# A change to a kernel

A Trainium2 kernel in Tile. Each change is traced through the code before it is run; then its result is given, and at the end why.

## The inputs

From the reference program:

~~~python
D_MODEL = 1024
BATCH = 1
SEQ = 256
DEPTH = 2
GRID_W = 64
CTX_LEN = 256
HEAD_DIM = 64
MIX_WIDTH = 1024
N_MOD = 9
FFN_HIDDEN = 2816
NORM_EPS = 1e-6
FOURIER_GROUPS = 4
FOURIER_WIDTH = FOURIER_GROUPS * HEAD_DIM
GLA_HEADS = 6
GLA_DK = 64
GLA_DV = 128
GLA_GATE_RANK = 16
GLA_TAU = 16.0
GLA_CHUNK = 64
CONV_GROUPS = 4
CONV_WIDTH = CONV_GROUPS * HEAD_DIM
CONV_TAPS = 3
DIFF_HEADS = 6
DIFF_DV = 2 * HEAD_DIM
Q_BLOCK = 128
ROPE_THETA = 10000.0
ROPE_AXIS_DIM = HEAD_DIM // 2
N_EVEN = (DEPTH + 1) // 2
N_ODD = DEPTH // 2
EVEN_SPLITS = (FOURIER_WIDTH, GLA_HEADS * GLA_DK, GLA_HEADS * GLA_DK, GLA_HEADS * GLA_DV, GLA_HEADS * GLA_DV, GLA_GATE_RANK, GLA_GATE_RANK)
EVEN_IN = sum(EVEN_SPLITS)
ODD_SPLITS = (CONV_WIDTH, CONV_WIDTH, CONV_WIDTH, DIFF_HEADS * 2 * HEAD_DIM, DIFF_HEADS * 2 * HEAD_DIM, DIFF_HEADS * DIFF_DV)
ODD_IN = sum(ODD_SPLITS)
N_MIXERS = 2
RET_QK_DIM = 256
RET_HEADS = D_MODEL // RET_QK_DIM
RET_V_DIM = 2 * RET_QK_DIM
RET_CHUNK = 128
def setup_inputs(seed=0):
    out = dict(first_inputs(seed))
    for name, value in second_inputs(seed + 1).items():
        if name != "x":
            out[name + "_2"] = value
    return out
def setup_inputs(seed=0):
    import zlib
    import numpy as np
    out = dict(_drawn_inputs(seed))
    spreads = {}
    factors = {'ada_b': 2.928,
     'norm_ffn1': 4.454,
     'norm_ffn2': 4.954,
     'gla_gate_b': 6.765,
     'gla_norm': 5.666,
     'conv_b': 187.438,
     'lambda_q1': 8.0,
     'lambda_k1': 8.0,
     'lambda_q2': 3.47,
     'diff_norm': 25.463,
     'rel_bias_2': 5.267}
    for name, (base, spread) in spreads.items():
        noise = np.random.default_rng([zlib.crc32(name.encode()), seed]).standard_normal(out[name].shape)
        drawn = base * np.exp(spread * noise) if base else spread * noise
        out[name] = jnp.asarray(drawn.astype(out[name].dtype))
    for name, factor in factors.items():
        out[name] = (out[name] * factor).astype(out[name].dtype)
    return out
~~~

## The kernel

This version passes the check below. Parts that the changes do not touch are left out, as marked.

~~~python
import math
from contextlib import ExitStack
import numpy as np
import concourse.bass as bass
import concourse.tile as tile
from concourse import mybir
from concourse.masks import make_identity
F32 = mybir.dt.float32
F32R = mybir.dt.float32r
BF16 = mybir.dt.bfloat16
I32 = mybir.dt.int32
AF = mybir.ActivationFunctionType
# ... lines 13 to 16 left out
P = 128
T = 256
T2 = 512
KD = 8
# ... lines 21 to 30 left out
def _build(ctx, tc, nc, A, out):
    ctx.enter_context(tc.manual_schedule())
    cp = ctx.enter_context(tc.tile_pool(name="cp", bufs=1))
    wp = ctx.enter_context(tc.tile_pool(name="wp", bufs=3))
    tp = ctx.enter_context(tc.tile_pool(name="tp", bufs=2))
# ... lines 36 to 38 left out
    V, S, G, PE = nc.vector, nc.scalar, nc.gpsimd, nc.tensor
    def pa(name):
        return psA.tile([P, T2], F32, tag="mm", name=name)
    def pb(name):
        return psB.tile([P, T2], F32, tag="sm", name=name)
    def act(out, in_, func=AF.Copy, **kw):
        S.activation(out=out, in_=in_, func=func, **kw)
    def tt(out, a, b, op):
        V.tensor_tensor(out=out, in0=a, in1=b, op=op)
    def gtt(out, a, b, op):
        G.tensor_tensor(out=out, in0=a, in1=b, op=op)
    def stt(out, a, s, b, op0, op1, **kw):
        V.scalar_tensor_tensor(out=out, in0=a, scalar=s, in1=b, op0=op0, op1=op1, **kw)
    def ts(out, a, s1, s2, op0, op1=None):
        if op1 is None:
            V.tensor_scalar(out=out, in0=a, scalar1=s1, scalar2=None, op0=op0)
        else:
            V.tensor_scalar(out=out, in0=a, scalar1=s1, scalar2=s2, op0=op0, op1=op1)
    K = {"clk": 0.0}
# ... lines 58 to 68 stand in the diff
                bg.remove(self)
# ... lines 70 to 75 stand in the diff
                j.step()
    def settle(jobs):
        jobs = [j for j in jobs if j.live]
        while jobs:
            for j in jobs:
                j.step()
            jobs = [j for j in jobs if j.live]
    def mm(out, lhsT, rhs, start=True, stop=True):
        PE.matmul(out, lhsT, rhs, start=start, stop=stop)
        n = out.shape[-1]
        K["clk"] += max(n, 256) / 2400.0 if lhsT.dtype == F32R else max(4 * n, 512) / 2400.0
# ... lines 87 to 90 left out
    def split(hi, lo, src):
        act(hi, src)
        tt(lo, src, hi.bitcast(F32), ALU.subtract)
# ... lines 94 to 98 left out
    zhi = cp.tile([P, KD, T2], F32R, name="zhi")
    zlo = cp.tile([P, KD, T2], F32R, name="zlo")
# ... lines 101 to 121 left out
    plan = []
    def plan_k(first, n):
        for i in range(n):
            plan.append((A["wk"][first + i], 2048))
    def plan_out(i, order):
        for d, hh in order:
            plan.append((A["wo"][i, d, hh], 1408))
    whole = [(d, hh) for d in range(KD) for hh in range(2)]
    def plan_ffn_halves(first, i):
        for hh in range(2):
# ... lines 132 to 137 stand in the diff
    plan_k(80, 12 + 4)
    plan_k(96, NF)
    plan_out(3, whole)
    plan_k(118, 24)
    for d in range(KD):
        plan.append((A["wr"][d], 2048))
# ... lines 144 to 148 left out
    RAW, SPL = 2, 3
    W = {"raw": {}, "spl": {}, "dma": 0, "split": 0, "use": 0, "freed": 0}
    def w_dma():
        i = W["dma"]
        ap, n = plan[i]
        t = wp.tile([P, 2048], F32, tag="raw", name=f"raw{i}", bufs=RAW)
        nc.sync.dma_start(out=t[:, 0:n], in_=ap)
        W["raw"][i] = t
        W["dma"] += 1
    def w_split():
        i = W["split"]
        n = plan[i][1]
        t = W["raw"].pop(i)
        hi = wp.tile([P, 2048], F32R, tag="whi", name=f"whi{i}", bufs=SPL)
        lo = wp.tile([P, 2048], F32R, tag="wlo", name=f"wlo{i}", bufs=SPL)
        split(hi[:, 0:n], lo[:, 0:n], t[:, 0:n])
        W["spl"][i] = (hi, lo)
        W["split"] += 1
    def pump():
        while W["dma"] < min(len(plan), W["split"] + RAW):
            w_dma()
        while W["split"] < min(len(plan), W["freed"] + SPL):
            w_split()
            while W["dma"] < min(len(plan), W["split"] + RAW):
                w_dma()
    class Chunk:
        def __init__(self, i, cols):
            hi, lo = W["spl"].pop(i)
# ... lines 177 to 179 left out
    def wget(cols=256, ahead=True):
        if ahead:
            pump()
        i = W["use"]
        if i >= W["split"]:
            pump()
        W["use"] += 1
        return Chunk(i, cols)
    def wfree():
        W["freed"] += 1
    mod = [cp.tile([P, 2, 72], F32, name=f"mod{l}") for l in range(2)]
    amul = cp.tile([P, 2, 3, 2, KD], F32, name="amul")
    ghalf = cp.tile([P, 2, 2, 2, KD], F32, name="ghalf")
    def mcol(l, c, s, j):
        return mod[l][:, c, s * 8 + j: s * 8 + j + 1]
    def acol(l, n, c, j):
        return amul[:, l, n, c, j:j + 1]
    units = [(l, s, j) for l in range(2) for s in range(2 if l == 0 else 0, 9) for j in range(8)]
    M = {"pos": 0, "fetched": 0}
# ... lines 199 to 204 stand in the diff
    def mod_steps(pool, n, last):
        for _ in range(n):
            i = M["pos"]
            if i >= last:
                return
            while M["fetched"] < min(last, i + 3):
# ... lines 211 to 221 left out
                V.tensor_tensor_reduce(out=jk, in0=t, in1=M["cc"][:, c], scale=1.0, scalar=0.0,
                                       op0=ALU.mult, op1=ALU.add, accum_out=mcol(l, c, s, j))
# ... lines 224 to 234 left out
    SEG = {0: slice(0, T), 1: slice(T, T2)}
    ALL = slice(0, T2)
    LAT = slice(0, T)
    def rstd(srcs, scale, eps):
        n = len(srcs)
        st = pb("stat")
        for i, group in enumerate(srcs):
            for q, a in enumerate(group):
                mm(st[:, i:i + 1], a, ones[:, 0:1], q == 0, q == len(group) - 1)
        ms = tp.tile([P, 8], F32, tag="ms", name="ms")
        ts(ms[:, 0:n], st[:, 0:n], scale, eps, ALU.mult, ALU.add)
        r = tp.tile([P, 8], F32, tag="rs", name="rs")
        gtt(r[:, 0:n], ms[:, 0:n], mhalf[:, 0:n], ALU.pow)
        return r
    def bcast(r, n):
        rb = pb("rb")
# ... lines 251 to 256 stand in the diff
            self.acc = tp.tile([P, T2], F32, tag="acc", name="acc", bufs=1)
            self.last = tp.tile([P, T2], F32, tag="sq7", name="sq7", bufs=1)
            self.jobs = {}
            self.apply = apply or self.modulated
        def add(self, j, sl):
            n = sl.stop - sl.start
            if j == 0:
                act(self.acc[:, sl], h[:, j, sl], AF.Square)
            elif j < 7:
                q = tp.tile([P, T2], F32, tag="sq", name="sq")
                act(q[:, 0:n], h[:, j, sl], AF.Square)
                if j < 6:
                    gtt(self.acc[:, sl], self.acc[:, sl], q[:, 0:n], ALU.add)
                else:
                    tt(self.acc[:, sl], self.acc[:, sl], q[:, 0:n], ALU.add)
            else:
                act(self.last[:, sl], h[:, j, sl], AF.Square)
                for c in range(2):
                    if SEG[c].start >= sl.start and SEG[c].stop <= sl.stop:
                        self.jobs[c] = Job(self.chain(c), 1.4)
        def chain(self, c):
            o = c * T
            r = rstd([[self.acc[:, o + i * P:o + (i + 1) * P], self.last[:, o + i * P:o + (i + 1) * P]] for i in range(2)],
# ... lines 280 to 292 stand in the diff
    def feat(ps, w, t, sl, yhi=None, ylo=None, ks=range(KD), first=True, last=True):
        yhi, ylo = (zhi, zlo) if yhi is None else (yhi, ylo)
        ks = list(ks)
        for k in ks:
            mm3(ps[:, sl], w.hi[:, k, t * P:(t + 1) * P], w.lo[:, k, t * P:(t + 1) * P],
                yhi[:, k, sl], ylo[:, k, sl], first and k == ks[0], last and k == ks[-1])
            tick()
    def tok(ps, w, q):
        for k in range(KD):
            mm3(ps, zhi[:, k, q * P:(q + 1) * P], zlo[:, k, q * P:(q + 1) * P], w.hi[:, k], w.lo[:, k], k == 0, k == KD - 1)
            tick()
    def f_item(ps, w, t, sl):
        n = ps[:, sl]
        return lambda k: (n, (w.hi[:, k, t * P:(t + 1) * P], zhi[:, k, sl]), (w.lo[:, k, t * P:(t + 1) * P], zhi[:, k, sl]),
                          (w.hi[:, k, t * P:(t + 1) * P], zlo[:, k, sl]))
# ... lines 308 to 310 left out
    def kouter(items, k0=0, k1=KD):
# ... lines 312 to 328 left out
    def ffn512(l, which, norm, nxt, side, begin=None):
        pss = begin() if begin else None
        with tc.tile_pool(name="fp", bufs=2) as fp, tc.tile_pool(name="ap", bufs=1) as ap:
            for hh in range(2):
# ... lines 333 to 335 left out
                if hh == 0:
                    if pss is None:
                        ws = [wget(ahead=False), wget(ahead=False)]
                        pss = [(pa("pg"), pa("pu")) for _ in ws]
# ... lines 340 to 348 left out
                while f < HF:
                    w = wget()
                    pg, pu = pa("pg"), pa("pu")
# ... lines 352 to 357 left out
                def drain(ps, j, c):
                    stt(h[:, j, SEG[c]], ps[:, SEG[c]], ghalf[:, l, which, c, j:j + 1], h[:, j, SEG[c]], ALU.mult, ALU.add)
                for j in range(KD - 1 if hh else KD):
                    w = wget(P)
                    ps = pa("po")
                    feat(ps, w, 0, ALL, ghi, glo, range(HF))
                    wfree()
                    for c in range(2):
                        drain(ps, j, c)
                    if hh:
                        nxt.add(j, ALL)
# ... lines 369 to 376 stand in the diff
                    wfree()
    def ffn256(begin, drain):
        with tc.tile_pool(name="fp", bufs=2) as fp:
            ghi = fp.tile([P, NF, T], F32R, tag="ghi", name="ghi", bufs=1)
            glo = fp.tile([P, NF, T], F32R, tag="glo", name="glo", bufs=1)
            ws = [wget(ahead=False), wget(ahead=False)]
            pss = [(pa("pg"), pa("pu")) for _ in ws]
            begin()
            kouter([f_item(pss[i][t], ws[i], t, LAT) for i in range(2) for t in range(2)])
            for f in range(NF):
                if f >= 2:
                    w = wget()
                    pg, pu = pa("pg"), pa("pu")
                    feat(pg, w, 0, LAT)
                    feat(pu, w, 1, LAT)
                else:
                    pg, pu = pss[f]
                wfree()
                gate_tile(fp, pg, pu, ghi, glo, f, LAT)
            for j in range(KD):
                ps = pa("po")
                for hh in range(2):
                    w = wget(P)
                    feat(ps, w, 0, LAT, ghi[:, hh * HF:(hh + 1) * HF], glo[:, hh * HF:(hh + 1) * HF], range(HF), hh == 0, hh == 1)
                    wfree()
                drain(j, ps)
    def even_mixer(norm):
        ep = ectx.enter_context(tc.tile_pool(name="ep", bufs=1))
        Lt = ep.tile([P, GLA_H, T2], F32, tag="L", name="Lt")
        Mt = ep.tile([P, GLA_H, T2], F32, tag="M", name="Mt")
# ... lines 407 to 417 stand in the diff
        nc.gpsimd.dma_start(out=scm, in_=A["smask"])
        attm = [[ep.tile([P, 4, P], F32, tag=f"attm{c}{d}", name=f"attm{c}{d}") for d in range(2)] for c in range(2)]
        for c in range(2):
            for d in range(2):
# ... lines 422 to 436 stand in the diff
        for c in range(2):
            for q in range(2):
                act(vt[:, 2 * c + q, 0:T], pv[c][q][:, LAT])
        def gates():
            yield 0.5
            for hd in range(GLA_H):
                pl = pb("pl")
                mm(pl, gw[:, hd], zg)
# ... lines 445 to 447 left out
                yield 0.6
            for hd in range(GLA_H):
                act(Lt[:, hd], Lt[:, hd], AF.Ln, bias=1.0)
                tt(Mt[:, hd], Mt[:, hd], Lt[:, hd], ALU.subtract)
                V.tensor_tensor_scan(out=Lt[0:64, hd], data0=scm[0:64], data1=Mt[0:64, hd], initial=0.0, op0=ALU.mult, op1=ALU.add)
# ... lines 453 to 460 stand in the diff
            for e in range(2):
                hd = 2 * p + e
                eb = ep.tile([P, T2], F32, tag="eb", name="eb", bufs=2)
                enb = ep.tile([P, T2], F32, tag="enb", name="enb", bufs=2)
# ... lines 465 to 467 left out
                for d in range(2):
                    dst = slice(64 * d, 64 * d + 64)
                    stt(qd[dst, e], pq[src], 0.125, eb[dst], ALU.mult, ALU.mult)
                    tt(kd[dst, e], pk[src], enb[dst], ALU.mult)
# ... lines 472 to 477 left out
            jobs = [None, None]
            def unit(c):
                sl = SEG[c]
# ... lines 481 to 500 left out
                kwT = ep.tile([P, 4, P], F32, tag="kwT", name="kwT", bufs=2)
# ... lines 502 to 521 left out
                po = pb("o")
                for e in range(2):
                    hd = 2 * p + e
                    for q in range(2):
# ... lines 526 to 528 left out
                        mm(o, vl, attm[c][1][:, 2 * e + q], False, False)
                        for n in (2 * q, 2 * q + 1):
                            mm(po[:, e * T + n * 64:e * T + (n + 1) * 64], Sn[c][:, e, n],
                               qd[:, e, c * T + n * 64:c * T + (n + 1) * 64], False, n == 2 * q + 1)
                og = ep.tile([P, T2], F32, tag="og", name="og", bufs=1)
                act(og, po, AF.Copy, scale=gla_g)
                sq = ep.tile([P, T2], F32, tag="sqo", name="sqo", bufs=1)
                act(sq, po, AF.Square)
                yield 1.6
                r = rstd([[sq[:, i * P:(i + 1) * P]] for i in range(4)], 1.0 / 128, 1e-6)
# ... lines 539 to 544 stand in the diff
        job = None
        for p in range(3):
            if p > 0:
                wv = wget()
                for t2 in range(2):
                    ps = pa("pv")
                    for q in range(2):
# ... lines 552 to 568 stand in the diff
                ps = pa("zr")
                feat(ps, w, t, ALL)
                hd = 2 * i + t
                sz = ep.tile([P, T2], F32, tag="eb", name="sz", bufs=2)
                act(sz, ps, AF.Silu)
                if i == 2:
# ... lines 575 to 580 stand in the diff
        nc.gpsimd.dma_start(out=cs, in_=A["f_cs"])
        ct = ep.tile([P, 2, 2, T], F32, tag="kd", name="ct")
        nc.gpsimd.dma_start(out=ct, in_=A["f_ct"])
        for t in range(2):
            ps = pa("pf")
            feat(ps, w, t, ALL)
            act(zf[:, t], ps)
        wfree()
        for hd in range(GLA_H):
            split(zhi[:, 2 + hd], zlo[:, 2 + hd], Yt[:, hd])
# ... lines 591 to 603 left out
    def odd_mixer(norm):
# ... lines 605 to 619 left out
        def rope(ps, hi, lo):
            xs = op.tile([P, T], F32, tag="xs", name="xs")
            act(xs, ps)
            sw = op.tile([P, T], F32, tag="sw", name="sw")
            V.stream_shuffle(sw, xs, [(i + 16) % 32 for i in range(32)])
            t1 = op.tile([P, T], F32, tag="t1", name="t1")
            gtt(t1, xs, ropc[:, 0], ALU.mult)
            tt(sw, sw, ropc[:, 1], ALU.mult)
            tt(sw, sw, t1, ALU.add)
            split(hi, lo, sw)
        def attn(hd, khi, klo, qhi, qlo, i):
            for qt in range(2):
                pss = []
                sm = op.tile([P, 8], F32, tag="smx", name="smx", bufs=4)
                for s in range(2):
                    r = slice(64 * s, 64 * s + 64)
                    ps = pb("sc")
                    qs = slice(qt * P, (qt + 1) * P)
                    mm3(ps, qhi[r, i, qs], qlo[r, i, qs], khi[r, i], klo[r, i], True, True)
                    V.tensor_reduce(out=sm[:, s:s + 1], in_=ps, axis=AX.X, op=ALU.max)
                    pss.append(ps)
                ts(sm[:, 2:4], sm[:, 0:2], -0.125, None, ALU.mult)
                es = []
                for s in range(2):
# ... lines 644 to 655 stand in the diff
                aT = op.tile([P, 4, P], F32, tag="aT", name="aT")
                act(aT, pt)
                if qt == 0:
                    po = pb("oo")
                yield 1.0
                for kt in range(4):
                    mm(po[:, qt * P:(qt + 1) * P], vt[:, kt, hd * P:(hd + 1) * P], aT[:, kt], kt == 0, kt == 3)
            og = op.tile([P, T], F32, tag="og", name="og")
            act(og, po[:, LAT], AF.Copy, scale=dg)
# ... lines 665 to 669 left out
            rb = bcast(r, 2)
# ... lines 671 to 674 left out
        job = None
        for i in range(3):
# ... lines 677 to 681 left out
            if i == 0:
                pv = [[pa("pv"), pa("pv")], [pb("pv"), pb("pv")]]
                for c in range(2):
                    norm.finish(c)
                    kouter([f_item(pk[t], wk, t, SEG[c]) for t in range(2)] +
                           [t_item(pv[c][q][:, LAT], wv, 2 * c + q) for q in range(2)])
                for c in range(2):
                    for q in range(2):
                        act(vt[:, 2 * c + q, 0:T], pv[c][q][:, LAT])
                wfree()
                wfree()
            else:
# ... lines 694 to 699 stand in the diff
            if i > 0:
                for c in range(2):
                    ps = pa("pv")
                    for q in range(2):
# ... lines 704 to 717 stand in the diff
        yhi, ylo = zhi[:, :, T:T2], zlo[:, :, T:T2]
        zc = op.tile([P, 2, T], F32, tag="zc", name="zc", bufs=1)
        w = wget()
        for t in range(2):
            ps = pa("pc")
            feat(ps, w, t, LAT)
            act(zc[:, t], ps[:, LAT])
        wfree()
        u = op.tile([P, 2, T + 2], F32, tag="u", name="u", bufs=1)
        G.memset(u[:, :, 0:1], 0.0)
# ... lines 728 to 753 left out
    def retention(begin):
# ... lines 755 to 762 left out
        def rope(dst, a, b):
            c, s = rt[:, 0], rt[:, 1]
            t = rp.tile([P, 2, T], F32, tag="rtmp", name="rtmp")
            tt(dst[:, 0], a, c, ALU.mult)
            tt(t[:, 0], b, s, ALU.mult)
            tt(dst[:, 1], a, s, ALU.mult)
            tt(t[:, 1], b, c, ALU.mult)
            tt(dst[:, 0], dst[:, 0], t[:, 0], ALU.subtract)
            tt(dst[:, 1], dst[:, 1], t[:, 1], ALU.add)
        def head(hd, qr, kr, v, sg):
# ... lines 773 to 783 left out
            for b in range(2):
                py = pb("y")
                for e in range(2):
                    vs = slice((2 * b + e) * P, (2 * b + e + 1) * P)
# ... lines 788 to 796 left out
            rb = bcast(r, 2)
# ... lines 798 to 802 left out
        job = None
        for hd in range(4):
            qk = []
            ws = [wget(ahead=hd > 0), wget(ahead=hd > 0)]
            if hd == 0:
                pss = [[pa("pqk"), pa("pqk")] for _ in range(2)]
                begin()
                kouter([f_item(pss[i][t], ws[i], t, LAT) for i in range(2) for t in range(2)])
            for i in range(2):
                if hd > 0:
                    ps = pa("pqk")
                    for t in range(2):
                        feat(ps[:, t * T:(t + 1) * T], ws[i], t, LAT)
                wfree()
                d = rp.tile([P, 2, T], F32, tag=f"qr{i}", name=f"qr{i}")
                if hd > 0:
                    rope(d, ps[:, 0:T], ps[:, T:T2])
                else:
                    rope(d, pss[i][0][:, LAT], pss[i][1][:, LAT])
                qk.append(d)
            v = rp.tile([P, 2, T2], F32, tag="rv", name="rv")
# ... lines 824 to 834 stand in the diff
                ts(v[:, q], v[:, q], vs[:, q, 3:4], None, ALU.subtract)
            sg = rp.tile([P, 4, T], F32, tag="rsg", name="rsg")
            for i in range(2):
                w = wget()
                for t in range(2):
                    ps = pa("pj")
                    feat(ps, w, t, LAT)
                    act(sg[:, 2 * i + t], ps[:, LAT], AF.Silu)
                wfree()
            if job:
                job.finish()
            job = Job(head(hd, qk[0], qk[1], v, sg))
# ... lines 847 to 850 left out
    class LN:
        def __init__(self, X, i, pool, out=None):
            self.X, self.i, self.pool, self.out = X, i, pool, out
            self.acc = pool.tile([P, T], F32, tag="lacc", name="lacc")
# ... lines 855 to 857 left out
        def tile(self, j, ps):
            X = self.X
            stt(X[:, j], X[:, j], ALPHA, ps, ALU.mult, ALU.add)
            if j == 1:
                tt(self.acc, X[:, 0], X[:, 1], ALU.add)
            elif 1 < j < 7:
                tt(self.acc, self.acc, X[:, j], ALU.add)
            if j == 6:
                self.job = Job(self.center(), 1.2)
            if j == 7:
                self.job.finish()
                self.sub(7)
                self.job = Job(self.chain(), 0.0)
# ... lines 871 to 881 left out
        def sub(self, j):
            X = self.X
            tt(X[:, j], X[:, j], self.m[:, 0:T], ALU.subtract)
            act(self.sq[:, j], X[:, j], AF.Square)
        def chain(self):
            X, i, pool = self.X, self.i, self.pool
# ... lines 888 to 899 left out
            rb = pb("lrb")
# ... lines 901 to 917 left out
        def finish(self):
            self.job.finish()
    def bias_lines():
        with tc.tile_pool(name="bp", bufs=1) as bp:
# ... lines 922 to 935 left out
    def dilated(begin, lines):
# ... lines 937 to 948 left out
        def quad(n, q, k, v):
            for hq in range(4):
# ... lines 951 to 962 left out
                V.tensor_tensor_reduce(out=e[:, 0:3], in0=p0[:, 0:384].rearrange("p (g t) -> p g t", g=3),
                                       in1=bs[:, :, 0:P][:, :, ::-1], accum_out=sm[:, 0:1], **kw)
                V.tensor_tensor_reduce(out=e[:, 3:7].rearrange("p (g a) t -> p g (a t)", g=2), in0=p1[0].rearrange("p (g t) -> p g t", g=2),
                                       in1=bs[:, 0:2][:, :, ::-1], accum_out=sm[:, 1:2], **kw)
                V.tensor_tensor_reduce(out=e[:, 7:9].rearrange("p a t -> p (a t)"), in0=p1[1][:, 0:T],
                                       in1=bs[:, 2][:, ::-1], accum_out=sm[:, 2:3], **kw)
                tt(sm[:, 1:2], sm[:, 1:2], sm[:, 2:3], ALU.max)
# ... lines 970 to 981 stand in the diff
                    for i in range(n_):
                        PE.transpose(pt[:, i * P:(i + 1) * P], e[:, 4 * b + i], ident)
                    if b % 2 == 0:
# ... lines 985 to 991 stand in the diff
                for g in range(3):
                    vg = v[:, :, g, hq * 64:(hq + 1) * 64]
                    mm(o[:, 0:P], vg[:, 0], pT[:, g], g == 0, g == 2)
                for g in range(3):
                    vg = v[:, :, g, hq * 64:(hq + 1) * 64]
                    mm(o[:, P:T], vg[:, 0], pT[:, 3 + 2 * g], g == 0, False)
                    mm(o[:, P:T], vg[:, 1], pT[:, 4 + 2 * g], False, g == 2)
                if hq % 2 == 1:
                    split(yhi[:, 2 * n + tl], ylo[:, 2 * n + tl], po[:, LAT])
                yield 0.2
        job = None
        for n in range(4):
# ... lines 1004 to 1006 left out
            for g in range(3):
                ws = [wget(ahead=n + g > 0), wget(ahead=n + g > 0)]
                if n + g == 0:
                    pss = [[pa("pqk"), pa("pqk")] for _ in range(2)]
                    begin()
                    kouter([f_item(pss[i][t], ws[i], t, LAT) for i in range(2) for t in range(2)])
                for i, dst in enumerate((q, k)):
                    if n + g > 0:
                        ps = pa("pqk")
                        for t in range(2):
                            feat(ps[:, t * T:(t + 1) * T], ws[i], t, LAT)
                        act(dst[:, g], ps.rearrange("p (a t) -> p a t", a=2), AF.Copy, scale=0.125 if i == 0 else 1.0)
                    else:
# ... lines 1020 to 1025 stand in the diff
                    tok(ps[:, t * T:(t + 1) * T], w, t)
                wfree()
                act(v[:, :, g], ps.rearrange("p (a t) -> p a t", a=2))
            if job:
                job.finish()
            job = Job(quad(n, q, k, v), 0.8)
        return yhi, ylo, job
    def start(norm):
        with tc.tile_pool(name="sp", bufs=1) as sp:
# ... lines 1035 to 1038 left out
            def fetch(j):
                t = sp.tile([P, KD, T], F32, tag="ad0", name=f"ad{j}", bufs=3)
                nc.sync.dma_start(out=t, in_=A["ada0"][j])
                ads.append(t)
            def gather(j):
                pm = pb("pm")
                V.memset(pm[:, 0:T], 0.0)
                for k in range(KD):
                    g = 32 * (k % 4)
                    mm(pm[g:g + 2, 0:T], cT[:, k], ads[j][:, k], k < 4, k >= 4)
                sb = sp.tile([P, T], F32, tag="pms", name="pms", bufs=2)
                act(sb, pm[:, 0:T])
                return pm, sb
            def spread(j, pm, sb):
                for i in range(2):
                    mm(pm[:, T + 2 * i:T + 2 * i + 2], sb[:, i * P:(i + 1) * P], sel)
                ts(mod[0][:, :, j], pm[:, T:T + 2], modb[:, 0, j:j + 1], None, ALU.add)
                ts(amul[:, 0, 0, :, j], pm[:, T + 2:T + 4], b1[:, j:j + 1], gains[:, 0, j:j + 1], ALU.add, ALU.mult)
            fetch(0)
            w_dma()
            fetch(1)
# ... lines 1060 to 1092 stand in the diff
    ffn512(0, 0, norm, nxt, lambda pool, n: mod_steps(pool, n, 56), begin=lambda: start(norm))
    norm = nxt
    ectx = ExitStack()
    even_mixer(norm)
    norm = RMS(0, 2, SH2)
    def mixed(ps, j, c):
        stt(h[:, j, SEG[c]], ps[:, SEG[c]], mcol(0, c, GM, j), h[:, j, SEG[c]], ALU.mult, ALU.add)
# ... lines 1100 to 1115 stand in the diff
        wfree()
    ectx.close()
    nxt = RMS(1, 0, SH1)
    ffn512(0, 1, norm, nxt, lambda pool, n: mod_steps(pool, n, 112))
    norm, nxt = nxt, RMS(1, 1, SHM)
    ffn512(1, 0, norm, nxt, lambda pool, n: mod_steps(pool, n, 128))
    norm = nxt
    ectx = ExitStack()
    yhi, ylo, tail = odd_mixer(norm)
    norm = RMS(1, 2, SH2)
    ws = [wget(), wget()]
    pss = [pa("po") for _ in range(4)]
# ... lines 1128 to 1131 left out
    for i in range(4):
        w = ws[i] if i < 2 else wget()
        for t in range(2):
            j = 2 * i + t
            ps = pss[j] if i < 2 else pa("po")
            feat(ps, w, t, LAT, yhi, ylo, range(6 if i < 2 else 0, KD), i >= 2, True)
            stt(h[:, j, LAT], ps[:, LAT], mcol(1, 0, GM, j), h[:, j, LAT], ALU.mult, ALU.add)
            norm.add(j, LAT)
        wfree()
    ectx.close()
# ... lines 1142 to 1148 stand in the diff
        nxt.add(j, LAT)
    ffn256(lambda norm=norm: norm.finish(0), drain1)
    norm = nxt
    lp = ctx.enter_context(tc.tile_pool(name="lp", bufs=1))
    lines = bias_lines()
    ectx = ExitStack()
    yh, job = retention(lambda norm=norm: norm.finish(0))
    ln = LN(X, 0, lp)
    ws = [wget(P), wget(P)]
    pss = [pa("po"), pa("po")]
# ... lines 1159 to 1168 left out
        ps = pss[j] if j < 2 else pa("po")
# ... lines 1170 to 1176 left out
    yhi, ylo, job = dilated(ln2.finish, lines)
    ln = LN(X, 2, lp)
    ws = [wget(), wget()]
    pss = [pa("po") for _ in range(4)]
# ... lines 1181 to 1271 left out
def _pack(inp):
    a = {k: np.asarray(v) for k, v in inp.items()}
    A = {}
# ... lines 1275 to 1284 left out
    A["lngb"] = fm(ln.reshape(8, 1024))
    gb = a["gla_gate_b"][0].reshape(2, GLA_H, 64).transpose(0, 2, 1).reshape(P, GLA_H)
    cw = a["conv_w"][0].reshape(3, 2, P).transpose(2, 1, 0).reshape(P, 6)
    cb = a["conv_b"][0].reshape(2, P).T
    A["smallc"] = np.concatenate([a["gla_norm"].reshape(P, 1), a["diff_norm"].reshape(P, 1), cw, cb, gb], 1)
    A["lamv"] = np.stack([a["lambda_q1"][0], a["lambda_q2"][0], a["lambda_k1"][0], a["lambda_k2"][0]], 1)
    ev = a["even_w_in"][0]
    zf, zq, zk, zv, zr, zgf, zgb = np.split(ev, np.cumsum([256, 384, 384, 768, 768, 16]), axis=1)
    vqk = np.concatenate([zv.reshape(1024, 3, 256), zq.reshape(1024, 3, P), zk.reshape(1024, 3, P)], 2).reshape(1024, -1)
    ev = np.concatenate([vqk, zr, zf], 1)
# ... lines 1295 to 1301 stand in the diff
    A["gw"] = gw.reshape(48, GLA_H, P)
    od = a["odd_w_in"][0]
    zb, zc, zx, oq, ok, ov = np.split(od, np.cumsum([256, 256, 256, 768, 768]), axis=1)
    kvq = np.concatenate([w.reshape(1024, 3, 256) for w in (ok, ov, oq)], 2).reshape(1024, -1)
    od = np.concatenate([kvq, zc, zx, zb], 1)
    rw = a["ret_w_in_2"][0]
    rq, rk, rv, rg = np.split(rw, [1024, 2048, 4096], axis=1)
    eo = lambda w: w.reshape(1024, 4, 128, 2).transpose(0, 1, 3, 2).reshape(1024, 4, 256)
    rw = np.concatenate([eo(rq), eo(rk), rv.reshape(1024, 4, 512), rg.reshape(1024, 4, 512)], 2).reshape(1024, -1)
    at = a["attn_w_in_2"][0].reshape(1024, 3, 3, 4, 256).transpose(0, 3, 2, 1, 4).reshape(1024, -1)
# ... lines 1312 to 1327 left out
    A = {k: nc.dram_tensor(k + "_dram", v.shape, F32, kind="ExternalInput").ap() for k, v in arrays.items()}
# ... lines 1329 to 1334 left out
~~~

## The check

Each version is built for the chip and then run in the instruction-level simulator with its race detector on. The run must end, and the outputs must be finite and agree with the reference within bounds. A version can fail by a data race, a semaphore race, a deadlock, NaN or inf, wrong values, a read of memory that it has not written, or a refusal by the build. The simulator fills memory that was never written with NaN and refuses most reads of bytes that still belong to an earlier tile. Tile gives a tile its slot at its first write; tiles of one tag take their slots in the order in which the code first writes them, while other ready work may be reordered; a deadlock over slots is found when the kernel is built.

## Change 1, to the kernel above

~~~diff
--- before.py
+++ after.py
@@ -58,11 +58,14 @@
     bg = []
     class Job:
         def __init__(self, gen, delay=0.0):
-            self.gen, self.wake, self.live = gen, K["clk"] + delay, True
+            self.gen, self.wake, self.live, self.passed = gen, K["clk"] + delay, True, set()
             bg.append(self)
         def step(self):
             try:
                 d = next(self.gen)
+                if isinstance(d, str):
+                    self.passed.add(d)
+                    d = 0.0
                 self.wake = K["clk"] + (d or 0.0)
             except StopIteration:
                 self.live = False
@@ -70,6 +73,12 @@
         def finish(self):
             while self.live:
                 self.step()
+        def until(self, mark):
+            while self.live and mark not in self.passed:
+                if gates_job and gates_job[0].live:
+                    gates_job[0].step()
+                self.step()
+    gates_job = []
     def tick():
         for j in list(bg):
             while j.live and j.wake <= K["clk"]:
@@ -132,6 +141,7 @@
             plan_k(first + HF * hh, HF)
             plan_out(i, [(d, hh) for d in range(KD)])
     plan_ffn_halves(0, 0)
+    plan.append((A["wg"], 384))
     plan_k(22, 10 + 4)
     plan_ffn_halves(36, 1)
     plan_ffn_halves(58, 2)
@@ -199,6 +209,7 @@
     def cond(pool):
         cc = pool.tile([P, 2, 1024], F32, tag="cc", name="cc")
         src = A["cc"]
+        G.tensor_copy(cc[:, 0, 0:1], amul[:, 0, 0, 0, 7:8])
         nc.gpsimd.dma_start(out=cc, in_=bass.AP(tensor=src.tensor, offset=src.offset, ap=[[0, P], [1024, 2], [1, 1024]]))
         act(cc, cc, AF.Silu)
         M["cc"] = cc
@@ -251,6 +262,14 @@
         for i in range(n):
             mm(rb[:, P * i:P * (i + 1)], r[:, i:i + 1].to_broadcast([P, P]), ident)
         return rb
+    def stages(gens):
+        prev = None
+        for g in gens:
+            next(g)
+            if prev is not None:
+                next(prev, None)
+            prev = g
+        next(prev, None)
     class RMS:
         def __init__(self, l, n, sh, apply=None):
             self.l, self.n, self.sh = l, n, sh
@@ -280,13 +299,13 @@
                      1.0 / 1024, 1e-6)
             yield 1.7
             rb = bcast(r, 2)
-            for j in range(KD):
-                self.apply(c, j, rb)
+            stages(self.apply(c, j, rb) for j in range(KD))
         def modulated(self, c, j, rb):
             sl = SEG[c]
             t = tp.tile([P, T], F32, tag="pt", name="pt", bufs=3)
             stt(t, h[:, j, sl], acol(self.l, self.n, c, j), rb[:, 0:T], ALU.mult, ALU.mult)
             act(zhi[:, j, sl], t, AF.Identity, bias=mcol(self.l, c, self.sh, j))
+            yield
             stt(zlo[:, j, sl], t, mcol(self.l, c, self.sh, j), zhi[:, j, sl].bitcast(F32), ALU.add, ALU.subtract)
         def finish(self, c):
             self.jobs[c].finish()
@@ -369,8 +388,8 @@
                     side(ap, 1 if hh else 2)
                 if hh:
                     w = wget(P)
-                    ps = pa("po")
                     for c in range(2):
+                        ps = pa("po")
                         feat(ps, w, 0, SEG[c], ghi, glo, range(HF))
                         drain(ps, 7, c)
                         nxt.add(7, SEG[c])
@@ -407,11 +426,6 @@
         vt = ep.tile([P, 4, 768], F32, tag="v", name="vt")
         gw = ep.tile([48, GLA_H, P], F32, tag="S", name="gw", bufs=2)
         nc.gpsimd.dma_start(out=gw, in_=A["gw"])
-        wgr = ep.tile([P, KD, 48], F32, tag="og", name="wgr")
-        nc.gpsimd.dma_start(out=wgr, in_=A["wg"])
-        wgh = ep.tile([P, KD, 48], F32R, tag="kwT", name="wgh", bufs=2)
-        wgl = ep.tile([P, KD, 48], F32R, tag="kwT", name="wgl", bufs=2)
-        split(wgh, wgl, wgr)
         msk = ep.tile([P, 2, P], F32, tag="msk", name="msk")
         nc.gpsimd.dma_start(out=msk, in_=A["gmask"])
         scm = ep.tile([P, T2], F32, tag="kw", name="scm")
@@ -422,15 +436,17 @@
                 G.memset(attm[c][d], 0.0)
         zg = ep.tile([48, T2], F32, tag="sqo", name="zg")
         pz = pb("pz")
+        wg = wget(48, ahead=False)
         wv = wget(ahead=False)
-        wq = wget(ahead=False)
         pv = [[pa("pv") for _ in range(2)] for _ in range(2)]
         def g_item(sl):
-            return lambda k: (pz[0:48, sl], (wgh[:, k], zhi[:, k, sl]), (wgl[:, k], zhi[:, k, sl]), (wgh[:, k], zlo[:, k, sl]))
+            return lambda k: (pz[0:48, sl], (wg.hi[:, k], zhi[:, k, sl]), (wg.lo[:, k], zhi[:, k, sl]), (wg.hi[:, k], zlo[:, k, sl]))
         for c in range(2):
             norm.finish(c)
             kouter([g_item(SEG[c])] + [t_item(pv[c][q][:, LAT], wv, 2 * c + q) for q in range(2)])
         wfree()
+        wfree()
+        pump()
         act(zg, pz[0:48])
         def vcopy(i, t2, ps):
             act(vt[:, 2 * t2:2 * t2 + 2, i * T:(i + 1) * T], ps.rearrange("p (a b) -> p a b", a=2))
@@ -453,8 +469,11 @@
                 V.tensor_tensor_scan(out=Lt[64:P, hd, ::-1], data0=scm[64:P, ::-1], data1=Mt[64:P, hd, ::-1], initial=0.0, op0=ALU.mult, op1=ALU.add)
                 yield 0.6
         gj = Job(gates())
+        gates_job.append(gj)
         Yt = Mt
         def pair(p, pq, pk):
+            while gj.live:
+                yield 0.3
             qd = ep.tile([P, 2, T2], F32, tag="qd", name="qd")
             kd = ep.tile([P, 2, T2], F32, tag="kd", name="kd")
             ebl = ep.tile([P, 2, KD], F32, tag="ebl", name="ebl", bufs=2)
@@ -539,6 +558,7 @@
                 yield 2.2
                 rb = bcast(r, 4)
                 tt(Yt[:, 2 * p:2 * p + 2, sl], og.rearrange("p (e t) -> p e t", e=2), rb.rearrange("p (e t) -> p e t", e=2), ALU.mult)
+            yield "scaled"
             yield 5.0
             yield from unit(1)
             yield from unit(0)
@@ -552,17 +572,17 @@
                         tok(ps[:, q * T:(q + 1) * T], wv, 2 * t2 + q)
                     vcopy(p, t2, ps)
                 wfree()
-                wq = wget()
+                pump()
+                job.until("scaled")
+            wq = wget()
             pq, pk = pa("pq"), pa("pk")
             feat(pq, wq, 0, ALL)
             feat(pk, wq, 1, ALL)
             wfree()
-            if p == 0:
-                gj.finish()
-            else:
+            pump()
+            if job:
                 job.finish()
             job = Job(pair(p, pq, pk))
-            tick()
         for i in range(3):
             w = wget()
             for t in range(2):
@@ -575,6 +595,7 @@
                     job.finish()
                 tt(Yt[:, hd], Yt[:, hd], sz, ALU.mult)
             wfree()
+            pump()
         w = wget()
         zf = ep.tile([P, 2, T2], F32, tag="qd", name="zf")
         cs = ep.tile([P, T], F32, tag="og", name="cs")
@@ -644,12 +665,12 @@
                     e = op.tile([P, T2], F32, tag=f"e{s}", name=f"e{s}")
                     act(e, pss[s], AF.Exp, scale=0.125, bias=sm[:, 2 + s:3 + s], accum_out=sm[:, 4 + s:5 + s])
                     es.append(e)
-                yield 3.2
+                yield 4.5
                 V.reciprocal(sm[:, 6:8], sm[:, 4:6])
                 tt(sm[:, 7:8], sm[:, 7:8], nlam, ALU.mult)
                 ts(es[1], es[1], sm[:, 7:8], None, ALU.mult)
                 stt(es[0], es[0], sm[:, 6:7], es[1], ALU.mult, ALU.add)
-                yield 1.8
+                yield 2.6
                 pt = pb("aT")
                 for kt in range(4):
                     PE.transpose(pt[:, kt * P:(kt + 1) * P], es[0][:, kt * P:(kt + 1) * P], ident)
@@ -694,6 +715,7 @@
                 for t in range(2):
                     feat(pk[t], wk, t, ALL)
                 wfree()
+                pump()
             for t in range(2):
                 split(khi[:, t, T:T2], klo[:, t, T:T2], pk[t][:, T:T2])
                 rope(pk[t][:, 0:T], khi[:, t, 0:T], klo[:, t, 0:T])
@@ -704,14 +726,17 @@
                         tok(ps[:, q * T:(q + 1) * T], wv, 2 * c + q)
                     act(vt[:, 2 * c:2 * c + 2, i * T:(i + 1) * T], ps.rearrange("p (a b) -> p a b", a=2))
                 wfree()
+                pump()
             wq = wget()
             qhi = op.tile([P, 2, T], F32R, tag="qhi", name="qhi")
             qlo = op.tile([P, 2, T], F32R, tag="qlo", name="qlo")
-            pq = pa("pq")
+            pq = [pa("pq"), pa("pq")]
             for t in range(2):
-                feat(pq[:, t * T:(t + 1) * T], wq, t, LAT)
-                rope(pq[:, t * T:(t + 1) * T], qhi[:, t], qlo[:, t])
+                feat(pq[t], wq, t, LAT)
             wfree()
+            pump()
+            for t in range(2):
+                rope(pq[t][:, LAT], qhi[:, t], qlo[:, t])
             if job:
                 job.finish()
             job = Job(pairs(i, khi, klo, qhi, qlo), 3.0)
@@ -824,11 +849,12 @@
             vs = rp.tile([P, 2, 4], F32, tag="vs", name="vs")
             for i in range(2):
                 w = wget()
-                ps = pa("pv")
                 for q in range(2):
-                    tok(ps[:, q * T:(q + 1) * T], w, q)
-                    act(v[:, q, i * T:(i + 1) * T], ps[:, q * T:(q + 1) * T], AF.Copy, accum_out=vs[:, q, i:i + 1])
+                    ps = pa("pv")
+                    tok(ps[:, LAT], w, q)
+                    act(v[:, q, i * T:(i + 1) * T], ps[:, LAT], AF.Copy, accum_out=vs[:, q, i:i + 1])
                 wfree()
+                pump()
             tt(vs[:, :, 2], vs[:, :, 0], vs[:, :, 1], ALU.add)
             ts(vs[:, :, 3], vs[:, :, 2], 1.0 / 512, None, ALU.mult)
             for q in range(2):
@@ -970,12 +996,12 @@
                 ts(sm[:, 4:6], sm[:, 0:2], -1.0, None, ALU.mult)
                 act(e[:, 0:3], e[:, 0:3], AF.Exp, bias=sm[:, 4:5], accum_out=sm[:, 6:7])
                 act(e[:, 3:9], e[:, 3:9], AF.Exp, bias=sm[:, 5:6], accum_out=sm[:, 7:8])
-                yield 3.6
+                yield 6.0
                 V.reciprocal(sm[:, 8:10], sm[:, 6:8])
                 ts(e[:, 0:3], e[:, 0:3], sm[:, 8:9], None, ALU.mult)
                 ts(e[:, 3:9], e[:, 3:9], sm[:, 9:10], None, ALU.mult)
                 pT = ap.tile([P, 9, P], F32, tag="pT", name="pT")
-                yield 1.5
+                yield 3.0
                 for b in range(3):
                     n_ = 4 if b < 2 else 1
                     pt = pb("pT")
@@ -985,7 +1011,7 @@
                         act(pT[:, 4 * b:4 * b + n_], pt[:, 0:n_ * P])
                     else:
                         V.tensor_copy(pT[:, 4:8], pt)
-                yield 1.3
+                yield 2.0
                 if hq % 2 == 0:
                     po = pb("po")
                 o = po[r]
@@ -1020,6 +1046,8 @@
                         for t in range(2):
                             act(dst[:, g, t], pss[i][t][:, LAT], AF.Copy, scale=0.125 if i == 0 else 1.0)
                     wfree()
+                    if n + g > 0:
+                        pump()
                 w = wget()
                 ps = pa("pv")
                 for t in range(2):
@@ -1060,33 +1088,63 @@
             w_dma()
             fetch(2)
             for j in range(KD):
-                norm.add(j, ALL)
-            for job in list(norm.jobs.values()):
-                bg.remove(job)
-            srcs = [[norm.acc[:, i * P:(i + 1) * P], norm.last[:, i * P:(i + 1) * P]] for i in range(4)]
-            r = rstd(srcs, 1.0 / 1024, 1e-6)
-            g0 = gather(0)
+                if j == 0:
+                    act(norm.acc, h[:, 0], AF.Square)
+                else:
+                    q = sp.tile([P, T2], F32, tag="sq0", name="sq0", bufs=3)
+                    act(q, h[:, j], AF.Square)
+                    tt(norm.acc, norm.acc, q, ALU.add)
+            r = rstd([[norm.acc[:, i * P:(i + 1) * P]] for i in range(4)], 1.0 / 1024, 1e-6)
+            g = [gather(0)]
             rb = bcast(r, 4)
             rs = sp.tile([P, T2], F32, tag="rsb", name="rsb")
             act(rs, rb)
-            ws = [wget(), wget(), wget()]
-            pss = [(pa("pg"), pa("pu")), (pa("pg"), pa("pu")), (pb("pg"), pb("pu"))]
-            items = [f_item(pss[i][t], ws[i], t, ALL) for i in range(3) for t in range(2)]
-            spread(0, *g0)
+            w_split()
+            spread(0, *g[0])
+            g.append(gather(1))
+            def z(j):
+                stages(norm.modulated(c, j, rs[:, SEG[c]]) for c in range(2))
+            z(0)
+            w_dma()
+            w_split()
+            ws, pss, items, done = [], [], [], []
+            def more():
+                w = wget(ahead=False)
+                ws.append(w)
+                p = pa if len(ws) < 3 else pb
+                pss.append((p("pg"), p("pu")))
+                items.append([f_item(pss[-1][t], w, t, ALL) for t in range(2)])
+                done.append(0)
+            more()
+            more()
             for j in range(KD):
-                for c in range(2):
-                    norm.modulated(c, j, rs[:, SEG[c]])
                 if j + 1 < KD:
-                    g0 = gather(j + 1)
-                    if j + 3 < KD:
-                        fetch(j + 3)
-                for it in items:
-                    ps, a, b, d = it(j)
-                    mm(ps, *a, j == 0, False)
+                    spread(j + 1, *g[j + 1])
+                    z(j + 1)
+                if j + 3 < KD:
+                    fetch(j + 3)
+                if j + 2 < KD:
+                    g.append(gather(j + 2))
+                if j == 2:
+                    w_split()
+                    more()
+                for i in range(len(ws)):
+                    while done[i] < min(j + 1, done[i] + 2):
+                        k = done[i]
+                        for it in items[i]:
+                            ps, a, b, d = it(k)
+                            mm(ps, *a, k == 0, False)
+                            mm(ps, *b, False, False)
+                            mm(ps, *d, False, k == KD - 1)
+                        done[i] += 1
+                        if i < 2 or k % 2 == 1:
+                            break
+            for k in range(done[2], KD):
+                for it in items[2]:
+                    ps, a, b, d = it(k)
+                    mm(ps, *a, k == 0, False)
                     mm(ps, *b, False, False)
-                    mm(ps, *d, False, j == KD - 1)
-                if j + 1 < KD:
-                    spread(j + 1, *g0)
+                    mm(ps, *d, False, k == KD - 1)
         return pss
     norm = RMS(0, 0, SH1)
     nxt = RMS(0, 1, SHM)
@@ -1100,16 +1158,17 @@
     for i in range(4):
         w = wget()
         for t in range(2):
-            ps = pa("po")
             j = 2 * i + t
             ks = [2, 3, 4, 5, 6, 7, 0, 1]
             if j < 7:
+                ps = pa("po")
                 feat(ps, w, t, ALL, ks=ks)
                 for c in range(2):
                     mixed(ps, j, c)
                 norm.add(j, ALL)
             else:
                 for c in range(2):
+                    ps = pa("po")
                     feat(ps, w, t, SEG[c], ks=ks)
                     mixed(ps, j, c)
                     norm.add(j, SEG[c])
@@ -1142,7 +1201,9 @@
     X = h[:, :, LAT]
     def final(c, j, rb):
         stt(X[:, j], X[:, j], gains[:, 6, j:j + 1], rb[:, 0:T], ALU.mult, ALU.mult)
-        split(zhi[:, j, LAT], zlo[:, j, LAT], X[:, j])
+        act(zhi[:, j, LAT], X[:, j])
+        yield
+        tt(zlo[:, j, LAT], X[:, j], zhi[:, j, LAT].bitcast(F32), ALU.subtract)
     nxt = RMS(0, 0, 0, final)
     def drain1(j, ps):
         stt(h[:, j, LAT], ps[:, LAT], ghalf[:, 1, 1, 0, j:j + 1], h[:, j, LAT], ALU.mult, ALU.add)
@@ -1295,7 +1356,7 @@
     wg = np.zeros((1024, 48), np.float32)
     wg[:, 0:16] = zgf
     wg[:, 32:48] = zgb
-    A["wg"] = wg.reshape(KD, P, 48).transpose(1, 0, 2)
+    A["wg"] = wg.reshape(KD, P, 48).transpose(1, 0, 2).reshape(P, 384)
     gw = np.zeros((48, GLA_H, 2, 64), np.float32)
     gw[0:16, :, 0] = a["gla_gate_w"][0, 0].reshape(16, GLA_H, 64)
     gw[32:48, :, 1] = a["gla_gate_w"][0, 1].reshape(16, GLA_H, 64)
~~~

### Trace

1. Hunks in order.
 - `Job.step` accepts string marks; new `until` and `gates_job`.
 - `plan` gains `(A["wg"], 384)` after the first 22 chunks.
 - `cond` gains a GpSimd copy into `cc` from `amul`.
 - `stages` interleaves generators; `modulated` and `final` become generators.
 - FFN and mixer tails take one `pa` tile per segment.
 - `even_mixer` drops `wgr/wgh/wgl` (tags `og`, `kwT`), uses `wg = wget(48)`, moves `wq`, adds `pump()`; `pair` waits for `gj`, marks "scaled".
 - `attn` and `quad` yields change.
 - Odd mixer, retention and dilated get `pump()`; the odd mixer and retention also split PSUM tiles.
 - `start` is reordered, with new tag `sq0`.
 - `_pack` flattens `wg`.

2. Marks. `isinstance(d, str)` adds to `passed` and sets `d = 0.0`, so `K["clk"] + (d or 0.0)` never sees a string. Can `until` spin for ever? Each trip steps `gates_job[0]` while live, then the pair. `gates` is finite, so `while gj.live: yield 0.3` ends and the pair reaches "scaled". In `tick`, that yield pushes `wake` 0.3 past the clock, so the inner while exits too.

3. Can `job.finish()` spin, since it does not step the gates? At p=0 `job` is None. At p=1 `job.until("scaled")` comes first, and "scaled" lies beyond the `gj.live` loop, so the gates are over by any `finish`. Closed.

4. Shared tags in `ep`: `gw` uses `S`, `zg` uses `sqo`, `scm` uses `kw`, all read by the gates. The pair's first tiles come after `gj.live` is false, so every gate reader is traced before a pair tile claims those tags. `Yt = Mt` is likewise written by the pair only after the gates finished with it.

5. Removed `tick()` after `Job(pair)`. For p=2 the pair now starts at the first tick of the first `zr` feat, with `wake` equal to the clock at creation. That precedes the first `sz` in tag `eb`, so `eb` use by the scaling section still comes before `sz`. `Yt[:, hd]` for i=0 and 1 belongs to pairs 0 and 1, already finished by p=1 and p=2.

6. PSUM slots there. Kernel lines hold four `pa` at once (`pv`), so at least four are usable. At p=1, `pq0` and `pk0` may stay unread while two `pv` tiles are filled: four in all. `vcopy` drains each, `until` then traces the reads of `pq0` and `pk0`, and only after that are `pq1` and `pk1` written. No fifth tile is demanded.

7. Weight order. The plan becomes 22 = wg, 23 = v0, 24 = qk0, 25 = v1. `wget(48, ahead=False)` takes 22, `wv` 23; two `wfree()` raise freed from 22 to 24; `pump()` splits to 27. `wq = wget()` takes 24, then 25 goes to `wv` at p=1, matching the `vqk` concatenation. Splits for 22 to 24 fit freed + 3 = 25.

8. Width. The DMA is `t[:, 0:384]` from a `[P, 384]` array; 8 × 48 = 384, in k-major order, so `wg.hi[:, k]` is the old `wgh[:, k]`, if `Chunk` cuts to the plan's length. Its three lines are left out; chunks of 1408 and 2048 with cols P already pass through it.

9. Can the early `pump()` calls block? A split on ScalarE waits for the freed chunk's matmuls. Those wait only for slots whose drains are traced earlier: for pk in the odd mixer the older `pq` tiles were consumed by `rope`; in dilated each `act(dst...)` precedes `wfree`. The Trainium skill says ScalarE and VectorE are strict FIFO, and the kernel is under `tc.manual_schedule()`, which keeps each engine's instructions in the order written, so trace order is the order to test, and no drain required by those matmuls sits behind the pump.

10. `stages`. `next(g)` issues the high part, then the previous generator's low part; the last is flushed by `next(prev, None)`. Two `pt` tiles overlap, with `bufs=3`. For `final`, `X[:, j]` is separate per j. Every shown caller of `modulated` goes through `stages`.

11. `start`, statistics. j=0 writes all of `norm.acc`, j=1 to 7 add `q`; `rstd` has one operand per group, so start and stop are both true. `norm.last` is no longer written in `start` and `norm.jobs` stays empty, and no background job needs removing. `sq0` costs 3 × 2 KiB inside `sp`, which is closed before the much larger `fp`/`ap` open.

12. `start`, weights. Two `w_dma` give dma=2. `w_split` makes split=1; `w_dma` loads raw2 into raw0's slot; `w_split` makes 2. Two `more()` use 0 and 1. At j=2 `w_split` finds raw2, split=3, and `more()` uses 2. No pump is triggered by `i >= W["split"]`.

13. `start`, loop. At j=0 `g` holds 0 and 1: `spread(1)`, `z(1)`, fetch 3, `gather(2)`. `fetch(3)` reuses ad0, whose `gather(0)` is past. At j=5 `gather(7)` reads `ads[7]`, fetched at j=4. Items 0 and 1 do k=j each trip. Item 2 at j=2 does k=0,1; at j=3 k=2,3; j=4 k=4; then 5, 6, 7. The trailing range is empty. k=0 starts, k=7 stops, and each `z(k)` was traced before.

14. `start`, `pb` banks. Before j=2, stat, pm and rb rotate. From j=2, pg and pu hold two while pm4 to pm7 come one at a time after the preceding `spread`. The old code had the same two held beside pm.

15. `cond`. Source `[P, 1]`, fp32 SBUF, legal on GpSimd. The writer is `spread(7)`, which sets `amul[:, 0, 0, :, 7]`. The `cond` call is left out, but its tile lives in a pool passed by the FFN, opened after `begin()`. Tile orders the copy and the DMA over `cc`.

16. Split PSUM tiles: `feat(ps, w, t, SEG[c])` writes the half that `drain`, `mixed` or `rope` reads; `tok(ps[:, LAT], w, q)` writes the 256 columns copied. No unwritten half is read. Longer yields only shift trace points; `finish` still closes each job.

17. Weighing: no fault was followed to a failure. The riskiest new access is the pair's start against the gates' tiles, closed by `while gj.live` together with `job.until("scaled")` before any `finish`. The left-out `Chunk` and `cond` call leave some doubt. The forecast is a pass.

Verdict before the run: it passes the check (chance of passing: 84 in 100).

### Result

The version passed the check.

## Why change 1 passed

A near version read memory that it had not written, or went out of bounds:

~~~text
RuntimeError: Attempt to read data for sbuf tensor zhi_75 (id: 7) accessed memory that's uninitialized
~~~

From that version to this one (the hunks that bear on the fault; one other is left out):

~~~diff
--- before.py
+++ after.py
@@ -1088,31 +1089,61 @@
             fetch(2)
             for j in range(KD):
-                norm.add(j, ALL)
-            for job in list(norm.jobs.values()):
-                bg.remove(job)
-            srcs = [[norm.acc[:, i * P:(i + 1) * P], norm.last[:, i * P:(i + 1) * P]] for i in range(4)]
-            r = rstd(srcs, 1.0 / 1024, 1e-6)
-            g0 = gather(0)
+                if j == 0:
+                    act(norm.acc, h[:, 0], AF.Square)
+                else:
+                    q = sp.tile([P, T2], F32, tag="sq0", name="sq0", bufs=3)
+                    act(q, h[:, j], AF.Square)
+                    tt(norm.acc, norm.acc, q, ALU.add)
+            r = rstd([[norm.acc[:, i * P:(i + 1) * P]] for i in range(4)], 1.0 / 1024, 1e-6)
+            g = [gather(0)]
             rb = bcast(r, 4)
             rs = sp.tile([P, T2], F32, tag="rsb", name="rsb")
             act(rs, rb)
-            ws = [wget(), wget(), wget()]
-            pss = [(pa("pg"), pa("pu")), (pa("pg"), pa("pu")), (pb("pg"), pb("pu"))]
-            items = [f_item(pss[i][t], ws[i], t, ALL) for i in range(3) for t in range(2)]
-            spread(0, *g0)
+            w_split()
+            spread(0, *g[0])
+            g.append(gather(1))
+            def z(j):
+                stages(norm.modulated(c, j, rs[:, SEG[c]]) for c in range(2))
+            z(0)
+            w_dma()
+            w_split()
+            ws, pss, items, done = [], [], [], []
+            def more():
+                w = wget(ahead=False)
+                ws.append(w)
+                p = pa if len(ws) < 3 else pb
+                pss.append((p("pg"), p("pu")))
+                items.append([f_item(pss[-1][t], w, t, ALL) for t in range(2)])
+                done.append(0)
+            more()
+            more()
             for j in range(KD):
-                for c in range(2):
-                    norm.modulated(c, j, rs[:, SEG[c]])
                 if j + 1 < KD:
-                    g0 = gather(j + 1)
-                    if j + 3 < KD:
-                        fetch(j + 3)
-                for it in items:
-                    ps, a, b, d = it(j)
-                    mm(ps, *a, j == 0, False)
+                    spread(j + 1, *g[j + 1])
+                    z(j + 1)
+                if j + 3 < KD:
+                    fetch(j + 3)
+                if j + 2 < KD:
+                    g.append(gather(j + 2))
+                if j == 2:
+                    w_split()
+                    more()
+                for i in range(len(ws)):
+                    while done[i] < min(j + 1, done[i] + 2):
+                        k = done[i]
+                        for it in items[i]:
+                            ps, a, b, d = it(k)
+                            mm(ps, *a, k == 0, False)
+                            mm(ps, *b, False, False)
+                            mm(ps, *d, False, k == KD - 1)
+                        done[i] += 1
+                        if i < 2 or k % 2 == 1:
+                            break
+            for k in range(done[2], KD):
+                for it in items[2]:
+                    ps, a, b, d = it(k)
+                    mm(ps, *a, k == 0, False)
                     mm(ps, *b, False, False)
-                    mm(ps, *d, False, j == KD - 1)
-                if j + 1 < KD:
-                    spread(j + 1, *g0)
+                    mm(ps, *d, False, k == KD - 1)
         return pss
     norm = RMS(0, 0, SH1)
~~~

`modulated` now contains `yield`, so calling it only builds a generator; its writes of `zhi` and `zlo` run when something steps it. That is Python's rule as the code uses it. `chain` steps it through `stages(self.apply(c, j, rb) for j in range(KD))`. `start` bypasses `chain`, so it needs its own driver, and it is the easiest place to miss.

The passing version has one: `stages(norm.modulated(c, j, rs[:, SEG[c]]) for c in range(2))` inside `z(j)`. `stages` steps each generator past `act(zhi[:, j, sl], ...)`, and later steps it to its end, which writes `zlo`. `z(0)` is traced before the loop and `z(j + 1)` in trip j, so every slice k is written before items 0, 1 or 2 multiply with it.

The near version kept the bare statement `norm.modulated(c, j, rs[:, SEG[c]])` in `start`. Its generator is dropped unstepped, so neither `zhi` nor `zlo` is written there, while `f_item` hands `zhi[:, k, sl]` to `mm`. The message names `zhi_75` as uninitialized but no instruction; the reader is likely the first gate matmul in `start`. Before this change `modulated` was a plain function and had no `yield`, so that same bare call did write.

On a chip. No chip run of this version is shown, and a pass in the simulator leaves that open.

The trace in hindsight. Step 10 decided it: "Every shown caller of `modulated` goes through `stages`" is true and is exactly what the near version lacks. Step 17 nevertheless ranked the pair's start as riskiest.

Steps 1 and 7 are false on the plan index. "after the first 22 chunks" and "22 = wg" count only `wk`. `plan_ffn_halves(0, 0)` also appends 8 `plan_out` entries per half, so 22 + 16 = 38: `wg` is 38, `wv` 39, `wq` 40. The two `wfree()` take freed from 38 to 40, and `pump()` may split to 43. The relative order stands.

Step 8 rested on the left-out `Chunk` lines and step 15 on the left-out `cond` call; the pass settles both for the simulator only.

To carry over. When a helper gains a `yield`, find every call of it and check that each one is stepped, above all a caller that bypasses the usual driver as `start` bypasses `chain`; a bare call writes nothing.
